# A change to a kernel

A Trainium2 kernel in Tile. Each change is traced through the code before it is run; then its result is given, and at the end why.

## The inputs

From the reference program:

~~~python
D_MODEL = 1024
BATCH = 1
SEQ = 1024
DEPTH = 1
DEC_BATCH = 8
DEC_SEQ = 1
PAST_LEN = 256
PAGE_SIZE = 128
HEAD_DIM = 64
HPG = 4
GROUPS = ((128, 1), (512, 4), (2048, 16))
N_HEADS = len(GROUPS) * HPG
ATTN_W = N_HEADS * HEAD_DIM
ATTN_OUT_W = HPG * HEAD_DIM
D_CONV = D_MODEL
CONV_K = 31
D_FF = int(math.ceil(8 * D_MODEL / 3 / 256)) * 256
D_PLE = 256
N_BUCKETS = 32
MAX_DIST = 2048
BLK = 128
EPS = 1e-6
NEG = -1e30
SCALE = HEAD_DIM ** -0.5
IN_SPLITS = (ATTN_W, 2 * ATTN_W, 3 * ATTN_W, 3 * ATTN_W + 2 * D_CONV)
IN_W = 3 * ATTN_W + 2 * D_CONV + 2 * D_MODEL
kernel_name = 'hybrid_dilated_attn_conformer_conv_decoder_step'
_drawn_inputs = setup_inputs
def setup_inputs(seed: int = 0) -> dict:
    key = jax.random.key(seed)
    ks = jax.random.split(key, 32)
    f32 = jnp.float32
    def nrm(k, shape, scale):
        return scale * jax.random.normal(k, shape, f32)
    def gain(k, shape):
        return 1.0 + 0.05 * jax.random.normal(k, shape, f32)
    cl = [min(w, PAST_LEN) for (w, _) in GROUPS]
    return {
        'x_prompt': nrm(ks[0], (BATCH, SEQ, D_MODEL), 1.0),
        'x_sample': nrm(ks[1], (DEC_BATCH, DEC_SEQ, D_MODEL), 1.0),
        'p_prompt': nrm(ks[2], (DEPTH, BATCH, SEQ, D_PLE), 1.0),
        'p_sample': nrm(ks[3], (DEPTH, DEC_BATCH, DEC_SEQ, D_PLE), 1.0),
        'cache_kv_w128': nrm(ks[4], (DEPTH, DEC_BATCH, cl[0], 2, HPG, HEAD_DIM), 1.0),
        'cache_kv_w512': nrm(ks[5], (DEPTH, DEC_BATCH, cl[1], 2, HPG, HEAD_DIM), 1.0),
        'cache_kv_w2048': nrm(ks[6], (DEPTH, DEC_BATCH, cl[2], 2, HPG, HEAD_DIM), 1.0),
        'state_conv': nrm(ks[7], (DEPTH, DEC_BATCH, CONV_K - 1, D_CONV), 0.5),
        'rel_bias': nrm(ks[8], (N_BUCKETS, N_HEADS), 0.5),
        'norm_mix_pre': gain(ks[9], (DEPTH, D_MODEL)),
        'w_in': nrm(ks[10], (DEPTH, D_MODEL, IN_W), D_MODEL ** -0.5),
        'conv_w': nrm(ks[11], (DEPTH, CONV_K, D_CONV), CONV_K ** -0.5),
        'conv_b': nrm(ks[12], (DEPTH, D_CONV), 0.02),
        'conv_ln_g': gain(ks[13], (DEPTH, D_CONV)),
        'conv_ln_b': nrm(ks[14], (DEPTH, D_CONV), 0.02),
        'w_conv_out': nrm(ks[15], (DEPTH, D_CONV, D_MODEL), D_CONV ** -0.5),
        'w_attn_out': nrm(ks[16], (DEPTH, ATTN_OUT_W, D_MODEL), ATTN_OUT_W ** -0.5),
        'w_out': nrm(ks[17], (DEPTH, D_MODEL, D_MODEL), D_MODEL ** -0.5),
        'norm_mix_post': gain(ks[18], (DEPTH, D_MODEL)),
        'norm_ffn_pre': gain(ks[19], (DEPTH, D_MODEL)),
        'w_ffn_in': nrm(ks[20], (DEPTH, D_MODEL, 2 * D_FF), D_MODEL ** -0.5),
        'w_ffn_out': nrm(ks[21], (DEPTH, D_FF, D_MODEL), D_FF ** -0.5),
        'norm_ffn_post': gain(ks[22], (DEPTH, D_MODEL)),
        'ple_norm': gain(ks[23], (DEPTH, D_MODEL)),
        'w_ple_gate': nrm(ks[24], (DEPTH, D_MODEL, D_MODEL), D_MODEL ** -0.5),
        'w_ple_proj': nrm(ks[25], (DEPTH, D_PLE, D_MODEL), D_PLE ** -0.5),
    }
def setup_inputs(seed=0):
    import zlib
    import numpy as np
    out = dict(_drawn_inputs(seed))
    spreads = {}
    factors = {'conv_ln_b': 3.47, 'ple_norm': 23.245}
    for name, (base, spread) in spreads.items():
        noise = np.random.default_rng([zlib.crc32(name.encode()), seed]).standard_normal(out[name].shape)
        drawn = base * np.exp(spread * noise) if base else spread * noise
        out[name] = jnp.asarray(drawn.astype(out[name].dtype))
    for name, factor in factors.items():
        out[name] = (out[name] * factor).astype(out[name].dtype)
    return out
~~~

## The kernel

This version passes the check below. Parts that the changes do not touch are left out, as marked.

~~~python
from collections import deque
from contextlib import ExitStack
import numpy as np
import concourse.bass as bass
import concourse.tile as tile
from concourse import mybir
from concourse._compat import with_exitstack
from concourse.masks import make_identity
F32 = mybir.dt.float32
F32R = mybir.dt.float32r
AF = mybir.ActivationFunctionType
ALU = mybir.AluOpType
AX = mybir.AxisListType
P = 128
S = 1024
NS = 8
T = S + NS
D = 1024
KT = D // P
DFF = 2816
EPS = 1e-6
NEG = -1e30
GROUPS = ((128, 1), (512, 4), (2048, 16))
CH = ((0, 384), (384, 384), (768, 264))
CW = 384
SLOT = 1056
NSLOT = 33
NRAW = 3
NSPL = 4
HID = (2, 4, 4, 4, 4, 4)
@with_exitstack
def decoder_step(ctx: ExitStack, tc: tile.TileContext, ins, outs):
    nc = tc.nc
    PSUM = bass.MemoryType.PSUM
    def pool(name, bufs, space=None):
        if space is None:
            return ctx.enter_context(tc.tile_pool(name=name, bufs=bufs))
        return ctx.enter_context(tc.tile_pool(name=name, bufs=bufs, space=space))
    const = pool("const", 1)
    actp = pool("actp", NSLOT)
    rawp = pool("rawp", NRAW)
    splp = pool("splp", NSPL)
    scp = pool("scp", 6)
    rlp = pool("rlp", 4)
    colp = pool("colp", 4)
    dram = pool("dram", 1, bass.MemoryType.DRAM)
    psg = pool("psg", 3, PSUM)
    psa = pool("psa", 1, PSUM)
    uid = [0]
    def nm(s):
        uid[0] += 1
        return f"{s}_{uid[0]}"
    def act(s, dt=F32):
        return actp.tile([P, SLOT], dt, tag="act", name=nm(s))
    def sc(s, shape=(P, 512)):
        return scp.tile(list(shape), F32, tag="sc", name=nm(s))
    def rl(s):
        return rlp.tile([P, CW], F32, tag="rl", name=nm(s))
    def bank():
        return psg.tile([P, 512], F32, tag="g", name=nm("g"))
    ALLM = ["m", "S0", "S1", "PT", "O"]
    mtags = deque(ALLM)
    def misc():
        nonlocal mtags
        mtags.rotate(-1)
        return psa.tile([P, 512], F32, tag=mtags[-1], name=nm("m"))
    V, A, G, TE, SY = nc.vector, nc.scalar, nc.gpsimd, nc.tensor, nc.sync
# ... lines 68 to 70 left out
    w_in, w_conv_out, w_out = ins["w_in"], ins["w_conv_out"], ins["w_out"]
# ... lines 72 to 76 left out
    def scratch(name, shape):
        return dram.tile(list(shape), F32, name=name)
# ... lines 79 to 82 left out
    d_x1 = scratch("d_x1", (KT, P, T))
# ... lines 84 to 86 left out
    ident = const.tile([P, P], F32, name="ident")
    make_identity(nc, ident)
    ones1 = const.tile([P, 1], F32, name="ones1")
    V.memset(ones1, 1.0)
    onesD = const.tile([P, P], F32, name="onesD")
    V.memset(onesD, 1.0 / D)
    mhalf = const.tile([P, 4], F32, name="mhalf")
    V.memset(mhalf, -0.5)
    ysp = const.tile([P, KT, NS], F32, name="ysp")
    taps = const.tile([P, KT, 31], F32, name="taps")
    vecs = const.tile([P, 8, KT], F32, name="vecs")
    NMs = [const.tile([P, 32], F32, name=f"nm{g}") for g in range(3)]
    Ls = [const.tile([P, 32], F32, name=f"l{g}") for g in range(3)]
    osm = const.tile([P, 2, NS], F32, name="osm")
    cc = const.tile([P, 44], F32, name="cc")
    (V_MIXPRE, V_CONVB, V_LNG, V_LNB, V_MIXPOST, V_FFNPRE, V_FFNPOST, V_PLE) = range(8)
    wq = []
    wt = {}
    w_emitted = [0, 0]
    def w_cols(w, c0, nk=KT):
        wq.append((w[c0 // P], nk))
        return len(wq) - 1
    def w_rows(w, k):
        wq.append((w[k * P:(k + 1) * P, :].rearrange("p (f m) -> p f m", m=P), 8))
        return len(wq) - 1
    raws = {}
    def ensure(i, ahead=2):
        i = min(i, len(wq) - 1)
        while w_emitted[0] <= min(i + ahead, len(wq) - 1):
            j = w_emitted[0]
            src, n = wq[j]
            r = rawp.tile([P, 8, P], F32, tag="raw", name=nm("raw"))
            SY.dma_start(r[:, :n], src)
            raws[j] = r
            w_emitted[0] += 1
            if w_emitted[0] - w_emitted[1] >= NRAW or w_emitted[1] <= i:
                split_next(i)
        while w_emitted[1] <= i:
            split_next(i)
    def split_next(i):
        j = w_emitted[1]
        if j > i or j not in raws:
            return
        r = raws.pop(j)
        n = wq[j][1]
        sp = splp.tile([P, 2, 8, P], F32R, tag="spl", name=nm("spl"))
        A.activation(sp[:, 0, :n], r[:, :n], AF.Copy)
        V.tensor_sub(sp[:, 1, :n], r[:, :n], sp[:, 0, :n].bitcast(F32))
        wt[j] = sp
        w_emitted[1] += 1
    def W(i):
        return wt[i]
    bg = deque()
    def pump(n):
        while n > 0 and bg:
            try:
                next(bg[0])
                n -= 1
            except StopIteration:
                bg.popleft()
    def drain_bg():
        pump(10 ** 9)
    def mm3(ps, n, hi_w, lo_w, xh, xl, first, last):
        TE.matmul(ps, hi_w, xh, start=first, stop=False)
        TE.matmul(ps, hi_w, xl, start=False, stop=False)
        TE.matmul(ps, lo_w, xh, start=False, stop=last)
    def gemm_bank(wi, xs, c, nk=KT):
        t0, n = CH[c]
        ps = bank()
        sp = W(wi)
        for k in range(nk):
            xh, xl = xs[k]
            mm3(ps[:, :n], n, sp[:, 0, k], sp[:, 1, k],
                xh[:, t0:t0 + n], xl[:, t0:t0 + n], k == 0, k == nk - 1)
        return ps
    def gemm_bank_rows(wis, f, xs, c):
        t0, n = CH[c]
        ps = bank()
        nk = len(wis)
        for k in range(nk):
            xh, xl = xs[k]
            sp = W(wis[k])
            mm3(ps[:, :n], n, sp[:, 0, f], sp[:, 1, f],
                xh[:, t0:t0 + n], xl[:, t0:t0 + n], k == 0, k == nk - 1)
        return ps
    def split_to(src, hi, lo, c):
        t0, n = CH[c]
        A.activation(hi[:, t0:t0 + n], src, AF.Copy)
        V.tensor_sub(lo[:, t0:t0 + n], src, hi[:, t0:t0 + n].bitcast(F32))
    def tok_blocks(c):
        n = CH[c][1]
        return [(b, b * P, min(P, n - b * P)) for b in range((n + P - 1) // P)]
    def token_rstd(acc, c):
        ps = misc()
        for b, o, n in tok_blocks(c):
            TE.transpose(ps[:n, o:o + P], acc[:, o:o + n], ident)
        cs = colp.tile([P, 3], F32, tag="col", name=nm("cs"))
        pv = ps[:, :CW].rearrange("p (b f) -> p b f", f=P)
        if c == 2:
            V.memset(cs, 1.0)
            V.tensor_reduce(cs[:, :2], pv[:, :2], axis=AX.X, op=ALU.add)
            V.tensor_reduce(cs[:NS, 2:3], pv[:NS, 2:3], axis=AX.X, op=ALU.add)
        else:
            V.tensor_reduce(cs, pv, axis=AX.X, op=ALU.add)
        r0 = colp.tile([P, 3], F32, tag="col", name=nm("r0"))
        V.tensor_scalar(r0, cs, 1.0 / D, EPS, op0=ALU.mult, op1=ALU.add)
        r1 = colp.tile([P, 3], F32, tag="col", name=nm("r1"))
        G.tensor_tensor(r1, r0, mhalf[:, :3], op=ALU.pow)
        return r1
    def bcast_cols(r1, c):
        rb = misc()
        for b, o, n in tok_blocks(c):
            TE.matmul(rb[:, o:o + n], r1[:n, b:b + 1].to_broadcast([n, P]), ident[:n, :n],
                      start=True, stop=True)
        return rb
    class SumSq:
        def __init__(self, c, slot=False):
            self.n, self.acc = CH[c][1], [None, None]
            self.pair = act("acc") if slot else None
        def add(self, f, src):
            n, e = self.n, f % 2
            if self.acc[e] is None:
                self.acc[e] = rl("acc") if self.pair is None else self.pair[:, e * CW:(e + 1) * CW]
                A.activation(self.acc[e][:, :n], src, AF.Square)
                return
            sq = sc("sq")
            A.activation(sq[:, :n], src, AF.Square)
            (G if e else V).tensor_add(self.acc[e][:, :n], self.acc[e][:, :n], sq[:, :n])
        def total(self):
            n = self.n
            V.tensor_add(self.acc[0][:, :n], self.acc[0][:, :n], self.acc[1][:, :n])
            return self.acc[0]
    def split_alt(src, hi, lo, c, f):
        t0, n = CH[c]
        A.activation(hi[:, t0:t0 + n], src, AF.Copy)
        (G if f % 2 else V).tensor_sub(lo[:, t0:t0 + n], src, hi[:, t0:t0 + n].bitcast(F32))
    def chunk_slots(name):
        sl = [act(name) for _ in range(4)]
        return sl, [sl[f // 2][:, f % 2 * CW:(f % 2 + 1) * CW] for f in range(KT)]
    def load_chunk(sl, src, c):
        t0, n = CH[c]
        for i, s in enumerate(sl):
            SY.dma_start(s[:, :2 * CW].rearrange("p (f t) -> p f t", t=CW)[:, :, :n],
                         src[2 * i:2 * i + 2, :, t0:t0 + n].rearrange("f p t -> p f t"))
    wi_pp = [w_rows(w_ple_proj, k) for k in range(2)]
    U0 = 2304
    wi_gate, wi_a, wi_qkv = {}, {}, {}
    triples = [(g, hp) for g in range(3) for hp in range(2)]
    for i in range(KT):
        wi_gate[i] = w_cols(w_in, U0 + D + i * P)
        wi_a[i] = w_cols(w_in, U0 + i * P)
        if i < 6:
            g, hp = triples[i]
            for j in range(3):
                wi_qkv[i, j] = w_cols(w_in, j * 768 + g * 256 + hp * P)
    wi_gB = [w_cols(w_in, U0 + 3 * D + i * P) for i in range(KT)]
    wi_gA = [w_cols(w_in, U0 + 2 * D + i * P) for i in range(KT)]
    wi_A = [w_rows(w_attn_out, k) for k in range(2)]
    wi_C = [w_cols(w_conv_out, i * P) for i in range(KT)]
    wi_O = [w_cols(w_out, i * P) for i in range(KT)]
    wi_ff = []
    h0 = 0
    for G_ in HID:
        gu = []
        for j in range(0, G_, 2):
            gu.append([(w_cols(w_ffn_in, (h0 + j + e) * P), w_cols(w_ffn_in, DFF + (h0 + j + e) * P))
                       for e in range(2)])
        wi_ff.append((gu, [w_rows(w_ffn_out, h0 + j) for j in range(G_)]))
        h0 += G_
    wi_P = [w_cols(w_ple_gate, i * P) for i in range(KT)]
    pin = [act("pT") for _ in range(2)]
    for k in range(2):
        SY.dma_start(pin[k][:, :T], pT_in[k])
    ensure(1, 0)
    SY.dma_start(vecs, ins["vecs"])
    def vec(v, f):
        return vecs[:, v, f:f + 1]
    xin = {}
    def load_x(c):
        xin[c] = chunk_slots("xin")
        load_chunk(xin[c][0], xT_in, c)
    load_x(0)
    ensure(2, 0)
    load_x(1)
    SY.dma_start(cc, ins["cc"])
    SY.dma_start(taps, ins["taps"])
    pTs = [(act("pTh", F32R), act("pTl", F32R)) for _ in range(2)]
    for c in range(3):
        t0, n = CH[c]
        for k in range(2):
            split_alt(pin[k][:, t0:t0 + n], pTs[k][0], pTs[k][1], c, k)
    hs = [(act("hh", F32R), act("hl", F32R)) for _ in range(KT)]
    def first_norm():
        for c in range(3):
            n = CH[c][1]
            xs = xin[c][1]
            sq = SumSq(c)
            for f in range(KT):
                sq.add(f, xs[f][:, :n])
# ... lines 286 to 303 left out
        t0, n = CH[c]
# ... lines 305 to 314 left out
    def setup():
# ... lines 316 to 338 left out
        tab = colp.tile([33, 12], F32, tag="tab", name="tab", bufs=1)
# ... lines 340 to 371 left out
        for half in range(2):
# ... lines 373 to 375 left out
            for s8 in range(8):
                s = half * 8 + s8
                g = (0,) * 8 + (1,) * 4 + (2, 0, 1, 2)
                TE.matmul(ps[:, s8 * 4:s8 * 4 + 4], oh[:33, s8 * P:(s8 + 1) * P],
                          tab[:, g[s] * 4:g[s] * 4 + 4], start=True, stop=True)
            V.tensor_copy(sbias[:, half * 32:(half + 1) * 32], ps[:, :32])
            yield
    biases = []
    sbias = const.tile([P, 64], F32, name="sbias")
    ys = [None] * KT
    ysum = [None]
    def conv(ct, z, t38):
        ya = act("y")
        yb = act("yb")
        V.tensor_scalar(ya[:, :S], z[:, 0:S], taps[:, ct, 0:1], vec(V_CONVB, ct), op0=ALU.mult, op1=ALU.add)
        yield
        V.tensor_scalar(yb[:, :S], z[:, 1:1 + S], taps[:, ct, 1:2], None, op0=ALU.mult)
        yield
        for j in range(2, 31):
            y = yb if j % 2 else ya
            V.scalar_tensor_tensor(y[:, :S], z[:, j:j + S], taps[:, ct, j:j + 1], y[:, :S],
                                   op0=ALU.mult, op1=ALU.add)
            yield
        V.tensor_add(ya[:, :S], ya[:, :S], yb[:, :S])
        V.scalar_tensor_tensor(ya[:, S:T], t38[:, 30:38], taps[:, ct, 30:31], ysp[:, ct],
                               op0=ALU.mult, op1=ALU.add)
        ys[ct] = ya
        if ct == 1:
            ysum[0] = act("ysum")
            G.tensor_add(ysum[0][:, :T], ys[0][:, :T], ya[:, :T])
        elif ct > 1:
            G.tensor_add(ysum[0][:, :T], ysum[0][:, :T], ya[:, :T])
        yield
    def pos_views(dst, src, g, t0, n):
        npr = min(n, S - t0)
        if g == 0:
            yield dst[:, t0:t0 + npr], src[:, :npr]
        elif g == 1:
            l0, nl = t0 // 4, npr // 4
            yield (dst[:, :S].rearrange("p (r l) -> p l r", r=4)[:, l0:l0 + nl, :],
                   src[:, :npr].rearrange("p (l r) -> p l r", r=4))
        else:
            l0, nl = t0 // 16, npr // 16
            dv = dst[:, :S].rearrange("p (j r i l) -> p l j i r", j=2, r=4, i=2)
            sv = src[:, :npr].rearrange("p (l j i r) -> p l j i r", j=2, i=2, r=4)
            for i in range(2):
                yield dv[:, l0:l0 + nl, :, i, :], sv[:, :, :, i, :]
        if npr < n:
            yield dst[:, S:T], src[:, npr:n]
    def stat_col(g, blk, head):
        if g == 0:
            return blk * 4 + head
        if g == 1:
            return (blk % 2) * 16 + head * 4 + blk // 2
        return (blk // 4) * 16 + head * 4 + blk % 4
    def o_view(o, g, blk):
        if g == 0:
            return o[:, blk * P:(blk + 1) * P]
        if g == 1:
            r, half = blk // 2, blk % 2
            return o[:, :S].rearrange("p (l r) -> p r l", r=4)[:, r, half * P:(half + 1) * P]
        j, r = blk // 4, blk % 4
        return o[:, :S].rearrange("p (l j i r) -> p j r i l", j=2, i=2, r=4)[:, j, r]
    def attn_steps(g, hp, qT, kT, vtok, oT, release):
        for blk in range(8):
# ... lines 441 to 443 left out
            def qk(blk=blk, prev=prev, ko=ko, st=st):
                k0 = (blk - 1) * P if prev else blk * P
                nk = 256 - ko
                sp = [psa.tile([P, 512], F32, tag=f"S{h}", name=nm("S")) for h in range(2)]
# ... lines 448 to 464 left out
            def pt(prev=prev, st=st):
                ps = psa.tile([P, 512], F32, tag="PT", name=nm("PT"))
# ... lines 467 to 478 left out
            def pv(blk=blk, prev=prev, st=st):
                ps = psa.tile([P, 512], F32, tag="O", name=nm("O"))
# ... lines 481 to 494 left out
    flight = deque()
    def attn_slot():
        new = steps.popleft() if steps else None
        if len(flight) > 1 and flight[1] is not None:
            flight[1][2]()
        if len(flight) > 1:
            flight.pop()
        if new is not None:
            new[0]()
        if flight and flight[0] is not None:
            flight[0][1]()
        flight.appendleft(new)
    def attn_busy():
        return bool(steps) or any(f is not None for f in flight)
    def qkv_out(i, j, src, dstT):
        g, hp = triples[i]
        ps = misc()
# ... lines 512 to 522 left out
    def kv_prompt_out(g, hp, dst, srcT):
        d = dst[g][hp]
        if g == 0:
            SY.dma_start(d, srcT[:, S - P:S])
        elif g == 1:
            SY.dma_start(d.rearrange("p (r l) -> p r l", r=4),
                         srcT[:, :S].rearrange("p (r l) -> p r l", r=4)[:, :, P:])
        else:
            SY.dma_start(d, srcT[:, :S])
    def to_tok(srcT, name):
        tok = act(name)
        for b0 in range(0, 8, 4):
            ps = misc()
            for e in range(4):
                TE.transpose(ps[:, e * P:(e + 1) * P], srcT[:, (b0 + e) * P:(b0 + e + 1) * P], ident)
            V.tensor_copy(tok[:, b0 * P:(b0 + 4) * P], ps)
        return tok
    held = {}
    def triple_bank(i, j, c):
        g, hp = triples[i]
        t0, n = CH[c]
        if c == 0:
            held[j] = act("qkv"[j] + "T")
        ps = gemm_bank(wi_qkv[i, j], hs, c)
        for dst, src in pos_views(held[j], ps, g, t0, n):
            A.activation(dst, src, AF.Copy, scale=0.125 if j == 0 else 1.0)
    def triple_done(i):
        g, hp = triples[i]
        qT, kT, vT = held[0], held[1], held[2]
        for j in range(3):
            qkv_out(i, j, None, held[j])
        vtok = to_tok(vT, "vtok")
        kv_prompt_out(g, hp, vTo, vT)
        kv_prompt_out(g, hp, kTo, kT)
        oT = act("oT")
        attn_steps(g, hp, qT, kT, vtok, oT, None)
    ohl = []
    def sample_attention():
        qkv = act("sq")
        SY.dma_start(qkv[:, :768], d_qkv[:, 0, :])
        score = colp.tile([P, 16, 4], F32, tag="score", name="score", bufs=1)
# ... lines 564 to 567 left out
        def load_kv(qi, t):
            kt = act("skv")
            kv = kt[:, :1024].rearrange("p (s f) -> p s f", s=4)
            if qi < 2:
                SY.dma_start(kv, c0[:, qi * 4:(qi + 1) * 4, t, :])
            elif qi == 2:
                SY.dma_start(kv, c1[:, :, 0, t, :])
            else:
                SY.dma_start(kv[:, 0], c2[:, 0, t, :])
                SY.dma_start(kt[:, 256:1024], d_qkv[:, 1 + t, :])
            return kt, kv
        def qv(g):
            return qkv[:, g * 256:(g + 1) * 256].rearrange("p (s f) -> p s f", s=1)
# ... lines 581 to 595 left out
        mx = colp.tile([P, 4], F32, tag="smx", name="smx", bufs=1)
        V.tensor_reduce(mx, score.rearrange("p s h -> p h s"), axis=AX.X, op=ALU.max)
        ps = misc()
        TE.transpose(ps[:4, :P], mx, ident)
        m4 = colp.tile([4, NS], F32, tag="m4", name="m4", bufs=1)
        V.tensor_reduce(m4, ps[:4, :P].rearrange("h (b k) -> h b k", k=16), axis=AX.X, op=ALU.max)
        m4x = colp.tile([4, NS, 16], F32, tag="m4x", name="m4x", bufs=1)
        V.tensor_copy(m4x, m4.rearrange("h (b o) -> h b o", o=1).to_broadcast([4, NS, 16]))
        ps = misc()
        TE.transpose(ps[:, :4], m4x.rearrange("h b k -> h (b k)"), ident[:4, :4])
        yield
        mb = colp.tile([P, 1, 4], F32, tag="mb", name="mb", bufs=1)
# ... lines 608 to 610 left out
        l4 = colp.tile([P, 4], F32, tag="l4", name="l4", bufs=1)
# ... lines 612 to 627 left out
        ps = misc()
# ... lines 629 to 633 left out
        rd = colp.tile([P, 16], F32, tag="srd", name="srd", bufs=1)
# ... lines 635 to 637 left out
    def combine():
# ... lines 639 to 643 left out
        for which, src in ((0, NMs), (1, Ls)):
# ... lines 645 to 667 left out
            if which == 0:
                M = act("cM")
# ... lines 670 to 687 left out
        fv = M[:16, 256:1024]
# ... lines 689 to 691 left out
        for hp in range(2):
# ... lines 693 to 712 left out
            V.tensor_copy(o3[0][:, S:T], osm[:, hp])
            hi, lo = act("oh", F32R), act("ol", F32R)
            A.activation(hi[:, :T], o3[0][:, :T], AF.Copy)
            V.tensor_sub(lo[:, :T], o3[0][:, :T], hi[:, :T].bitcast(F32))
            ohl.append((hi, lo))
            yield
    bg.append(setup())
    mtags = deque(["m"])
    for i in range(KT):
        sig = []
        for c in range(3):
            ensure(wi_gate[i] + (2 if c else 1))
            t0, n = CH[c]
            ps = gemm_bank(wi_gate[i], hs, c)
            s = rl("sg")
            A.activation(s[:, :n], ps[:, :n], AF.Sigmoid)
            sig.append(s)
            if i >= 6:
                attn_slot()
            pump(3)
        z = act("z")
        G.memset(z[:, :30], 0.0)
        t38 = colp.tile([P, 38], F32, tag="t38", name=nm("t38"), bufs=3)
        for c in range(3):
            ensure(wi_a[i] + 2)
            t0, n = CH[c]
            ps = gemm_bank(wi_a[i], hs, c)
            npr = min(n, S - t0)
            V.tensor_mul(z[:, 30 + t0:30 + t0 + npr], ps[:, :npr], sig[c][:, :npr])
            if c == 2:
                V.tensor_mul(t38, ps[:, 226:264], sig[c][:, 226:264])
            attn_slot()
            pump(2)
        ps = misc()
        TE.transpose(ps[:38, :P], t38, ident)
        r = sc("zrow", (38, P))
        V.tensor_copy(r, ps[:38, :P])
        SY.dma_start(cvp[:, i * P:(i + 1) * P], r[:30, :])
        SY.dma_start(cvs[:, 29, i * P:(i + 1) * P], r[30:38, :])
        bg.append(conv(i, z, t38))
        if i < 6:
            for j in range(3):
                for c in range(3):
                    ensure(wi_qkv[i, j] + 2)
                    triple_bank(i, j, c)
                    attn_slot()
                    pump(3)
            while attn_busy():
                attn_slot()
            triple_done(i)
        if i == 5:
            bg.append(sample_attention())
    while attn_busy():
        attn_slot()
    def layer_norm():
        for c in range(3):
            t0, n = CH[c]
            mb = misc()
            TE.matmul(mb[:, :n], onesD, ysum[0][:, t0:t0 + n], start=True, stop=True)
            sq = SumSq(c)
            for f in range(KT):
                yv = ys[f][:, t0:t0 + n]
                V.tensor_sub(yv, yv, mb[:, :n])
                sq.add(f, yv)
                if f % 2:
                    yield
            r1 = token_rstd(sq.total(), c)
            yield
            rb = bcast_cols(r1, c)
            for f in range(KT):
                yv = ys[f][:, t0:t0 + n]
                V.scalar_tensor_tensor(yv, yv, vec(V_LNG, f), rb[:, :n], op0=ALU.mult, op1=ALU.mult)
                s = sc("sw")
                A.activation(s[:, :n], yv, AF.Sigmoid, bias=vec(V_LNB, f))
                V.scalar_tensor_tensor(yv, yv, vec(V_LNB, f), s[:, :n], op0=ALU.add, op1=ALU.mult)
                yield
    bg.append(combine())
    bg.append(layer_norm())
    for wis, dst in ((wi_gB, d_gB), (wi_gA, d_gA)):
        for i in range(KT):
            for c in range(3):
                ensure(wis[i] + 2)
                t0, n = CH[c]
                ps = gemm_bank(wis[i], hs, c)
                s = rl("sg")
                A.activation(s[:, :n], ps[:, :n], AF.Sigmoid)
                SY.dma_start(dst[i, :, t0:t0 + n], s[:, :n])
                pump(4)
    drain_bg()
    ss = [(act("sh", F32R), act("sl", F32R)) for _ in range(KT)]
    def swish():
        for c in range(3):
            t0, n = CH[c]
            for f in range(KT):
                split_alt(ys[f][:, t0:t0 + n], ss[f][0], ss[f][1], c, f)
                yield
    bg.append(swish())
    ensure(wi_A[1])
    for c in range(3):
        t0, n = CH[c]
        for f in range(KT):
            ga = rl("ga")
            SY.dma_start(ga[:, :n], d_gA[f, :, t0:t0 + n])
            ps = gemm_bank_rows(wi_A, f, ohl, c)
            o = sc("mA")
            V.tensor_mul(o[:, :n], ps[:, :n], ga[:, :n])
            SY.dma_start(d_mA[f, :, t0:t0 + n], o[:, :n])
            pump(1)
    drain_bg()
    def blocks(wis, fn, per=4):
        for b0 in range(0, len(wis), per):
            blk = wis[b0:b0 + per]
            for c in range(3):
                for e, wi in enumerate(blk):
                    if c == 0:
                        ensure(wi, 2)
                    fn(b0 + e, wi, c)
                    if c == 2:
                        ensure(blk[0] + per + e, 2)
    mixs = [(act("mh", F32R), act("ml", F32R)) for _ in range(KT)]
    def c_bank(f, wi, c):
        t0, n = CH[c]
        gb, ma = rl("gb"), rl("ma")
        SY.dma_start(gb[:, :n], d_gB[f, :, t0:t0 + n])
        SY.dma_start(ma[:, :n], d_mA[f, :, t0:t0 + n])
        ps = gemm_bank(wi, ss, c)
        V.tensor_mul(gb[:, :n], ps[:, :n], gb[:, :n])
        V.tensor_add(gb[:, :n], gb[:, :n], ma[:, :n])
        split_to(gb[:, :n], mixs[f][0], mixs[f][1], c)
    blocks(wi_C, c_bank)
    chains = []
    def tick():
        for ch in list(chains):
            ch[1] -= 1
            if ch[1] <= 0:
                try:
                    ch[1] = next(ch[0])
                except StopIteration:
                    chains.remove(ch)
    def norm_chain(c, ms, sq, v_post, d_res, v_pre, dsts, d_save):
        t0, n = CH[c]
        sl, res = chunk_slots("res")
        load_chunk(sl, d_res, c)
        yield 1
        r1 = token_rstd(sq.total(), c)
        yield 1
        rb = bcast_cols(r1, c)
        sq2 = SumSq(c, True)
        for f in range(KT):
            mv = ms[f][:, t0:t0 + n]
            V.scalar_tensor_tensor(mv, mv, vec(v_post, f), rb[:, :n], op0=ALU.mult, op1=ALU.mult)
            V.tensor_add(mv, mv, res[f][:, :n])
            sq2.add(f, mv)
            if d_save is not None:
                SY.dma_start(d_save[f, :, t0:t0 + n], mv)
            if f % 4 == 3:
                yield 1
        r1 = token_rstd(sq2.total(), c)
        yield 1
        rb = bcast_cols(r1, c)
        for f in range(KT):
            hf = sc("hf")
            V.scalar_tensor_tensor(hf[:, :n], ms[f][:, t0:t0 + n], vec(v_pre, f), rb[:, :n],
                                   op0=ALU.mult, op1=ALU.mult)
            split_alt(hf[:, :n], dsts[f][0], dsts[f][1], c, f)
            if f % 4 == 3:
                yield 1
    ms = [act("mo") for _ in range(KT)]
    accs = [None] * 3
    def o_bank(f, wi, c):
        t0, n = CH[c]
        if f == 0:
            accs[c] = SumSq(c, True)
        ps = gemm_bank(wi, mixs, c)
        A.activation(ms[f][:, t0:t0 + n], ps[:, :n], AF.Copy)
        accs[c].add(f, ms[f][:, t0:t0 + n])
        tick()
        if f == KT - 1:
            chains.append([norm_chain(c, ms, accs[c], V_MIXPOST, xT_in, V_FFNPRE, mixs, d_x1), 0])
    blocks(wi_O, o_bank)
    h2 = mixs
    def cache_copies():
        for g in range(3):
            Lg = caches[g].shape[1]
            for b in range(NS):
                SY.dma_start(kvs[g][b, :Lg - 1].rearrange("s t h d -> s (t h d)"),
                             caches[g][b, 1:].rearrange("s t h d -> s (t h d)"))
                yield 4
        for b in range(NS):
            SY.dma_start(cvs[b, :29, :], state[b, 1:, :])
            yield 4
    chains.append([cache_copies(), 40])
    hid = [(act("uh", F32R), act("ul", F32R)) for _ in range(4)]
    fac = [act("fa") for _ in range(KT)]
    for gi, (gu, wo) in enumerate(wi_ff):
        nh = len(wo)
        for pi, pairs in enumerate(gu):
            nxt = gu[pi + 1][0][0] if pi + 1 < len(gu) else wo[0]
            for c in range(3):
                t0, n = CH[c]
                for e, (wg, wu) in enumerate(pairs):
                    if c == 0:
                        ensure(wg, 2)
                    ps = gemm_bank(wg, h2, c)
                    tick()
                    s = rl("sl")
                    A.activation(s[:, :n], ps[:, :n], AF.Silu)
                    if c == 0:
                        ensure(wu, 2)
                    if c == 2:
                        ensure(nxt + 2 * e, 2)
                    ps = gemm_bank(wu, h2, c)
                    tick()
                    V.tensor_mul(s[:, :n], ps[:, :n], s[:, :n])
                    hh, hl = hid[pi * 2 + e]
                    split_to(s[:, :n], hh, hl, c)
                    if c == 2:
                        ensure(nxt + 2 * e + 1, 2)
        last = gi == len(wi_ff) - 1
        for c in range(3):
            t0, n = CH[c]
            for f in range(KT):
                if c == 0 and f == 0:
                    ensure(wo[-1], 2)
                ps = gemm_bank_rows(wo, f, hid[:nh], c)
                fv = fac[f][:, t0:t0 + n]
                if gi == 0:
                    V.tensor_copy(fv, ps[:, :n])
                else:
                    V.tensor_add(fv, fv, ps[:, :n])
                if last:
                    if f == 0:
                        accs[c] = SumSq(c, True)
                    accs[c].add(f, fv)
                    if f % 2:
                        tick()
                    if f == KT - 1:
                        chains.append([norm_chain(c, fac, accs[c], V_FFNPOST, d_x1, V_PLE, h2, None), 0])
    def p_bank(f, wi, c):
        t0, n = CH[c]
        pp = rl("ppr")
        SY.dma_start(pp[:, :n], d_pp[f, :, t0:t0 + n])
        ps = gemm_bank(wi, h2, c)
        tick()
        g = sc("pg")
        A.activation(g[:, :n], ps[:, :n], AF.Sigmoid)
        V.tensor_mul(g[:, :n], g[:, :n], pp[:, :n])
        yv = fac[f][:, t0:t0 + n]
        V.tensor_add(yv, yv, g[:, :n])
        SY.dma_start(yT[f, :, t0:t0 + n], yv)
    blocks(wi_P, p_bank)
def _t5_bucket(dist):
    n_b, max_d = 32, 2048
    dist = np.asarray(dist).astype(np.int32)
    ex = n_b // 2
    d = np.maximum(dist, 1).astype(np.float32)
    large = ex + np.floor(np.log(d / ex) / np.log(max_d / ex) * (n_b - ex)).astype(np.int32)
    large = np.minimum(large, n_b - 1)
    return np.where(dist < ex, dist, large).astype(np.int32)
def _constants():
    oh = np.zeros((32, 3, 130), np.float32)
    for g, (win, dil) in enumerate(GROUPS):
        for i in range(129):
            oh[int(_t5_bucket((128 - i) * dil)), g, i] = 1.0
# ... lines 977 to 1002 left out
_INS = ['x_prompt', 'x_sample', 'p_prompt', 'p_sample', 'cache_kv_w128', 'cache_kv_w512', 'cache_kv_w2048',
# ... lines 1004 to 1006 left out
_TILED = ('w_in', 'w_conv_out', 'w_out', 'w_ffn_in', 'w_ple_gate')
_VECS = ('norm_mix_pre', 'conv_b', 'conv_ln_g', 'conv_ln_b', 'norm_mix_post', 'norm_ffn_pre',
         'norm_ffn_post', 'ple_norm')
_OUTS = {'yT': (KT, P, T), 'kT0': (2, P, 128), 'kT1': (2, P, 512), 'kT2': (2, P, 1024),
# ... lines 1011 to 1029 left out
def _rows(k, v, g):
    n = k.shape[2]
    r = np.stack([k.reshape(256, n).T, v.reshape(256, n).T], 1)
    if g == 1:
        r = r.reshape(4, n // 4, 2, 256).swapaxes(0, 1)
    elif g == 2:
        r = r.reshape(2, 4, 2, n // 16, 2, 256).transpose(3, 0, 2, 1, 4, 5)
    return np.ascontiguousarray(r).reshape(1, 1, n, 2, 4, 64)
def kernel(**inputs):
    import concourse.bacc as _bacc
    import concourse.tile as _tile
    from concourse.bass_utils import run_bass_kernel_spmd as _run
    nc = _bacc.Bacc("TRN2", target_bir_lowering=False, num_devices=1)
    laid = _lay_out({n: np.asarray(inputs[n]) for n in _INS})
    arrays, ins, outs = {}, {}, {}
    for name, a in laid.items():
        arrays[f"in_{name}_dram"] = a
        ins[name] = nc.dram_tensor(f"in_{name}_dram", a.shape, mybir.dt.from_np(a.dtype), kind="ExternalInput").ap()
    for name, shape in _OUTS.items():
        outs[name] = nc.dram_tensor(f"out_{name}_dram", shape, F32, kind="ExternalOutput").ap()
    for n in ('kT', 'vT', 'kvs'):
        outs[n] = [outs[f"{n}{g}"] for g in range(3)]
    with _tile.TileContext(nc, schedule_with_timeline_sim=True) as tc:
        decoder_step(tc, ins, outs)
    res = _run(nc, [arrays], core_ids=[0]).results[0]
    o = {n: np.asarray(res[f"out_{n}_dram"]) for n in _OUTS}
    y = np.ascontiguousarray(o['yT'].reshape(D, T).T)
    kvp = [_rows(o[f'kT{g}'], o[f'vT{g}'], g) for g in range(3)]
    return (y[:S].reshape(1, S, D), y[S:].reshape(NS, 1, D), *kvp, o['cvp'].reshape(1, 1, 30, D),
            *(o[f'kvs{g}'][None] for g in range(3)), o['cvs'][None])
~~~

## The check

Each version is built for the chip and then run in the instruction-level simulator with its race detector on. The run must end, and the outputs must be finite and agree with the reference within bounds. A version can fail by a data race, a semaphore race, a deadlock, NaN or inf, wrong values, a read of memory that it has not written, or a refusal by the build. The simulator fills memory that was never written with NaN and refuses most reads of bytes that still belong to an earlier tile. Tile gives a tile its slot at its first write; tiles of one tag take their slots in the order in which the code first writes them, while other ready work may be reordered; a deadlock over slots is found when the kernel is built.

## Change 1, to the kernel above

~~~diff
--- before.py
+++ after.py
@@ -24,10 +24,12 @@
 CH = ((0, 384), (384, 384), (768, 264))
 CW = 384
 SLOT = 1056
-NSLOT = 33
+NSLOT = 42
 NRAW = 3
-NSPL = 4
-HID = (2, 4, 4, 4, 4, 4)
+LOW = 0
+BUD = 3.2
+CYCLES = [("u", 0), ("u", 1)] + [x for i in range(6) for x in (("t", i), ("u", i + 2))]
+HID = (4, 4, 4, 4, 4, 2)
 @with_exitstack
 def decoder_step(ctx: ExitStack, tc: tile.TileContext, ins, outs):
     nc = tc.nc
@@ -39,8 +41,7 @@
     const = pool("const", 1)
     actp = pool("actp", NSLOT)
     rawp = pool("rawp", NRAW)
-    splp = pool("splp", NSPL)
-    scp = pool("scp", 6)
+    scp = pool("scp", 5)
     rlp = pool("rlp", 4)
     colp = pool("colp", 4)
     dram = pool("dram", 1, bass.MemoryType.DRAM)
@@ -110,40 +111,34 @@
         wq.append((w[k * P:(k + 1) * P, :].rearrange("p (f m) -> p f m", m=P), 8))
         return len(wq) - 1
     raws = {}
-    def ensure(i, ahead=2):
+    def ensure(i):
         i = min(i, len(wq) - 1)
-        while w_emitted[0] <= min(i + ahead, len(wq) - 1):
-            j = w_emitted[0]
-            src, n = wq[j]
-            r = rawp.tile([P, 8, P], F32, tag="raw", name=nm("raw"))
-            SY.dma_start(r[:, :n], src)
-            raws[j] = r
-            w_emitted[0] += 1
-            if w_emitted[0] - w_emitted[1] >= NRAW or w_emitted[1] <= i:
-                split_next(i)
         while w_emitted[1] <= i:
-            split_next(i)
-    def split_next(i):
-        j = w_emitted[1]
-        if j > i or j not in raws:
-            return
-        r = raws.pop(j)
-        n = wq[j][1]
-        sp = splp.tile([P, 2, 8, P], F32R, tag="spl", name=nm("spl"))
-        A.activation(sp[:, 0, :n], r[:, :n], AF.Copy)
-        V.tensor_sub(sp[:, 1, :n], r[:, :n], sp[:, 0, :n].bitcast(F32))
-        wt[j] = sp
-        w_emitted[1] += 1
+            while w_emitted[0] < min(w_emitted[1] + NRAW, len(wq)):
+                j = w_emitted[0]
+                src, n = wq[j]
+                r = rawp.tile([P, 8 * P], F32, tag="raw", name=nm("raw"))
+                SY.dma_start(r[:, :n * P].rearrange("p (k m) -> p k m", m=P), src)
+                raws[j] = r
+                w_emitted[0] += 1
+            j = w_emitted[1]
+            r, n = raws.pop(j), wq[j][1]
+            hi, lo = act("wh", F32R), act("wl", F32R)
+            A.activation(hi[:, :n * P], r[:, :n * P], AF.Copy)
+            V.tensor_sub(lo[:, :n * P], r[:, :n * P], hi[:, :n * P].bitcast(F32))
+            wt[j] = tuple(x[:, :n * P].rearrange("p (k m) -> p k m", m=P) for x in (hi, lo))
+            w_emitted[1] += 1
     def W(i):
         return wt[i]
     bg = deque()
-    def pump(n):
-        while n > 0 and bg:
+    def pump(us):
+        tc.cur_priority += LOW
+        while us > 0 and bg:
             try:
-                next(bg[0])
-                n -= 1
+                us -= next(bg[0]) or 1.0
             except StopIteration:
                 bg.popleft()
+        tc.cur_priority -= LOW
     def drain_bg():
         pump(10 ** 9)
     def mm3(ps, n, hi_w, lo_w, xh, xl, first, last):
@@ -156,7 +151,7 @@
         sp = W(wi)
         for k in range(nk):
             xh, xl = xs[k]
-            mm3(ps[:, :n], n, sp[:, 0, k], sp[:, 1, k],
+            mm3(ps[:, :n], n, sp[0][:, k], sp[1][:, k],
                 xh[:, t0:t0 + n], xl[:, t0:t0 + n], k == 0, k == nk - 1)
         return ps
     def gemm_bank_rows(wis, f, xs, c):
@@ -166,7 +161,7 @@
         for k in range(nk):
             xh, xl = xs[k]
             sp = W(wis[k])
-            mm3(ps[:, :n], n, sp[:, 0, f], sp[:, 1, f],
+            mm3(ps[:, :n], n, sp[0][:, f], sp[1][:, f],
                 xh[:, t0:t0 + n], xl[:, t0:t0 + n], k == 0, k == nk - 1)
         return ps
     def split_to(src, hi, lo, c):
@@ -232,10 +227,11 @@
     U0 = 2304
     wi_gate, wi_a, wi_qkv = {}, {}, {}
     triples = [(g, hp) for g in range(3) for hp in range(2)]
-    for i in range(KT):
-        wi_gate[i] = w_cols(w_in, U0 + D + i * P)
-        wi_a[i] = w_cols(w_in, U0 + i * P)
-        if i < 6:
+    for kind, i in CYCLES:
+        if kind == "u":
+            wi_gate[i] = w_cols(w_in, U0 + D + i * P)
+            wi_a[i] = w_cols(w_in, U0 + i * P)
+        else:
             g, hp = triples[i]
             for j in range(3):
                 wi_qkv[i, j] = w_cols(w_in, j * 768 + g * 256 + hp * P)
@@ -257,7 +253,7 @@
     pin = [act("pT") for _ in range(2)]
     for k in range(2):
         SY.dma_start(pin[k][:, :T], pT_in[k])
-    ensure(1, 0)
+    ensure(1)
     SY.dma_start(vecs, ins["vecs"])
     def vec(v, f):
         return vecs[:, v, f:f + 1]
@@ -266,7 +262,7 @@
         xin[c] = chunk_slots("xin")
         load_chunk(xin[c][0], xT_in, c)
     load_x(0)
-    ensure(2, 0)
+    ensure(2)
     load_x(1)
     SY.dma_start(cc, ins["cc"])
     SY.dma_start(taps, ins["taps"])
@@ -388,14 +384,14 @@
         ya = act("y")
         yb = act("yb")
         V.tensor_scalar(ya[:, :S], z[:, 0:S], taps[:, ct, 0:1], vec(V_CONVB, ct), op0=ALU.mult, op1=ALU.add)
-        yield
+        yield 0.7
         V.tensor_scalar(yb[:, :S], z[:, 1:1 + S], taps[:, ct, 1:2], None, op0=ALU.mult)
-        yield
+        yield 0.7
         for j in range(2, 31):
             y = yb if j % 2 else ya
             V.scalar_tensor_tensor(y[:, :S], z[:, j:j + S], taps[:, ct, j:j + 1], y[:, :S],
                                    op0=ALU.mult, op1=ALU.add)
-            yield
+            yield 1.2
         V.tensor_add(ya[:, :S], ya[:, :S], yb[:, :S])
         V.scalar_tensor_tensor(ya[:, S:T], t38[:, 30:38], taps[:, ct, 30:31], ysp[:, ct],
                                op0=ALU.mult, op1=ALU.add)
@@ -405,7 +401,7 @@
             G.tensor_add(ysum[0][:, :T], ys[0][:, :T], ya[:, :T])
         elif ct > 1:
             G.tensor_add(ysum[0][:, :T], ysum[0][:, :T], ya[:, :T])
-        yield
+        yield 1.3
     def pos_views(dst, src, g, t0, n):
         npr = min(n, S - t0)
         if g == 0:
@@ -718,23 +714,21 @@
             yield
     bg.append(setup())
     mtags = deque(["m"])
-    for i in range(KT):
+    def u_pair(i):
         sig = []
         for c in range(3):
-            ensure(wi_gate[i] + (2 if c else 1))
+            ensure(wi_gate[i] + 1)
             t0, n = CH[c]
             ps = gemm_bank(wi_gate[i], hs, c)
             s = rl("sg")
             A.activation(s[:, :n], ps[:, :n], AF.Sigmoid)
             sig.append(s)
-            if i >= 6:
-                attn_slot()
-            pump(3)
+            pump(BUD)
         z = act("z")
         G.memset(z[:, :30], 0.0)
-        t38 = colp.tile([P, 38], F32, tag="t38", name=nm("t38"), bufs=3)
+        t38 = colp.tile([P, 38], F32, tag="t38", name=nm("t38"), bufs=4)
         for c in range(3):
-            ensure(wi_a[i] + 2)
+            ensure(wi_a[i] + 1)
             t0, n = CH[c]
             ps = gemm_bank(wi_a[i], hs, c)
             npr = min(n, S - t0)
@@ -742,7 +736,7 @@
             if c == 2:
                 V.tensor_mul(t38, ps[:, 226:264], sig[c][:, 226:264])
             attn_slot()
-            pump(2)
+            pump(BUD)
         ps = misc()
         TE.transpose(ps[:38, :P], t38, ident)
         r = sc("zrow", (38, P))
@@ -750,18 +744,20 @@
         SY.dma_start(cvp[:, i * P:(i + 1) * P], r[:30, :])
         SY.dma_start(cvs[:, 29, i * P:(i + 1) * P], r[30:38, :])
         bg.append(conv(i, z, t38))
-        if i < 6:
-            for j in range(3):
-                for c in range(3):
-                    ensure(wi_qkv[i, j] + 2)
-                    triple_bank(i, j, c)
-                    attn_slot()
-                    pump(3)
-            while attn_busy():
+    def triple(i):
+        for j in range(3):
+            for c in range(3):
+                ensure(wi_qkv[i, j] + 1)
+                triple_bank(i, j, c)
                 attn_slot()
-            triple_done(i)
+                pump(BUD)
+        while attn_busy():
+            attn_slot()
+        triple_done(i)
         if i == 5:
             bg.append(sample_attention())
+    for kind, i in CYCLES:
+        (u_pair if kind == "u" else triple)(i)
     while attn_busy():
         attn_slot()
     def layer_norm():
@@ -791,13 +787,13 @@
     for wis, dst in ((wi_gB, d_gB), (wi_gA, d_gA)):
         for i in range(KT):
             for c in range(3):
-                ensure(wis[i] + 2)
+                ensure(wis[i] + 1)
                 t0, n = CH[c]
                 ps = gemm_bank(wis[i], hs, c)
                 s = rl("sg")
                 A.activation(s[:, :n], ps[:, :n], AF.Sigmoid)
                 SY.dma_start(dst[i, :, t0:t0 + n], s[:, :n])
-                pump(4)
+                pump(BUD)
     drain_bg()
     ss = [(act("sh", F32R), act("sl", F32R)) for _ in range(KT)]
     def swish():
@@ -819,16 +815,16 @@
             SY.dma_start(d_mA[f, :, t0:t0 + n], o[:, :n])
             pump(1)
     drain_bg()
-    def blocks(wis, fn, per=4):
+    def blocks(wis, fn, per):
         for b0 in range(0, len(wis), per):
             blk = wis[b0:b0 + per]
             for c in range(3):
                 for e, wi in enumerate(blk):
                     if c == 0:
-                        ensure(wi, 2)
+                        ensure(wi + (1 if e + 1 < per else 0))
                     fn(b0 + e, wi, c)
                     if c == 2:
-                        ensure(blk[0] + per + e, 2)
+                        ensure(blk[-1] + 1 + min(e, 3))
     mixs = [(act("mh", F32R), act("ml", F32R)) for _ in range(KT)]
     def c_bank(f, wi, c):
         t0, n = CH[c]
@@ -839,7 +835,7 @@
         V.tensor_mul(gb[:, :n], ps[:, :n], gb[:, :n])
         V.tensor_add(gb[:, :n], gb[:, :n], ma[:, :n])
         split_to(gb[:, :n], mixs[f][0], mixs[f][1], c)
-    blocks(wi_C, c_bank)
+    blocks(wi_C, c_bank, 4)
     chains = []
     def tick():
         for ch in list(chains):
@@ -851,17 +847,19 @@
                     chains.remove(ch)
     def norm_chain(c, ms, sq, v_post, d_res, v_pre, dsts, d_save):
         t0, n = CH[c]
-        sl, res = chunk_slots("res")
-        load_chunk(sl, d_res, c)
         yield 1
         r1 = token_rstd(sq.total(), c)
         yield 1
         rb = bcast_cols(r1, c)
-        sq2 = SumSq(c, True)
+        sq2 = SumSq(c)
         for f in range(KT):
             mv = ms[f][:, t0:t0 + n]
+            if f % 2 == 0:
+                res = act("res")
+                SY.dma_start(res[:, :2 * CW].rearrange("p (f t) -> p f t", t=CW)[:, :, :n],
+                             d_res[f:f + 2, :, t0:t0 + n].rearrange("f p t -> p f t"))
             V.scalar_tensor_tensor(mv, mv, vec(v_post, f), rb[:, :n], op0=ALU.mult, op1=ALU.mult)
-            V.tensor_add(mv, mv, res[f][:, :n])
+            V.tensor_add(mv, mv, res[:, f % 2 * CW:f % 2 * CW + n])
             sq2.add(f, mv)
             if d_save is not None:
                 SY.dma_start(d_save[f, :, t0:t0 + n], mv)
@@ -882,14 +880,14 @@
     def o_bank(f, wi, c):
         t0, n = CH[c]
         if f == 0:
-            accs[c] = SumSq(c, True)
+            accs[c] = SumSq(c)
         ps = gemm_bank(wi, mixs, c)
         A.activation(ms[f][:, t0:t0 + n], ps[:, :n], AF.Copy)
         accs[c].add(f, ms[f][:, t0:t0 + n])
         tick()
         if f == KT - 1:
             chains.append([norm_chain(c, ms, accs[c], V_MIXPOST, xT_in, V_FFNPRE, mixs, d_x1), 0])
-    blocks(wi_O, o_bank)
+    blocks(wi_O, o_bank, 8)
     h2 = mixs
     def cache_copies():
         for g in range(3):
@@ -904,50 +902,55 @@
     chains.append([cache_copies(), 40])
     hid = [(act("uh", F32R), act("ul", F32R)) for _ in range(4)]
     fac = [act("fa") for _ in range(KT)]
-    for gi, (gu, wo) in enumerate(wi_ff):
-        nh = len(wo)
+    def gu_pair(pi, e, wg, wu, c):
+        t0, n = CH[c]
+        ps = gemm_bank(wg, h2, c)
+        tick()
+        s = sc("sl")
+        A.activation(s[:, :n], ps[:, :n], AF.Silu)
+        ps = gemm_bank(wu, h2, c)
+        tick()
+        V.tensor_mul(s[:, :n], ps[:, :n], s[:, :n])
+        hh, hl = hid[pi * 2 + e]
+        split_to(s[:, :n], hh, hl, c)
+    def ffn_out(gi, wo, f, c):
+        t0, n = CH[c]
+        ps = gemm_bank_rows(wo, f, hid[:len(wo)], c)
+        fv = fac[f][:, t0:t0 + n]
+        if gi == 0:
+            V.tensor_copy(fv, ps[:, :n])
+        else:
+            V.tensor_add(fv, fv, ps[:, :n])
+        if f % 2:
+            tick()
+    for gi, (gu, wo) in enumerate(wi_ff[:-1]):
         for pi, pairs in enumerate(gu):
             nxt = gu[pi + 1][0][0] if pi + 1 < len(gu) else wo[0]
             for c in range(3):
-                t0, n = CH[c]
                 for e, (wg, wu) in enumerate(pairs):
                     if c == 0:
-                        ensure(wg, 2)
-                    ps = gemm_bank(wg, h2, c)
-                    tick()
-                    s = rl("sl")
-                    A.activation(s[:, :n], ps[:, :n], AF.Silu)
-                    if c == 0:
-                        ensure(wu, 2)
+                        ensure(wu + (1 if e == 0 else 0))
+                    gu_pair(pi, e, wg, wu, c)
                     if c == 2:
-                        ensure(nxt + 2 * e, 2)
-                    ps = gemm_bank(wu, h2, c)
-                    tick()
-                    V.tensor_mul(s[:, :n], ps[:, :n], s[:, :n])
-                    hh, hl = hid[pi * 2 + e]
-                    split_to(s[:, :n], hh, hl, c)
-                    if c == 2:
-                        ensure(nxt + 2 * e + 1, 2)
-        last = gi == len(wi_ff) - 1
+                        ensure(nxt + 2 * e + 1)
+        ensure(wo[-1])
         for c in range(3):
+            for f in range(KT):
+                ffn_out(gi, wo, f, c)
+        ensure(wo[-1] + 3)
+    gu, wo = wi_ff[-1]
+    gi = len(wi_ff) - 1
+    for c in range(3):
+        for e, (wg, wu) in enumerate(gu[0]):
+            ensure(wu + 1)
+            gu_pair(0, e, wg, wu, c)
+        ensure(wo[-1] + 1)
+        accs[c] = SumSq(c)
+        for f in range(KT):
+            ffn_out(gi, wo, f, c)
             t0, n = CH[c]
-            for f in range(KT):
-                if c == 0 and f == 0:
-                    ensure(wo[-1], 2)
-                ps = gemm_bank_rows(wo, f, hid[:nh], c)
-                fv = fac[f][:, t0:t0 + n]
-                if gi == 0:
-                    V.tensor_copy(fv, ps[:, :n])
-                else:
-                    V.tensor_add(fv, fv, ps[:, :n])
-                if last:
-                    if f == 0:
-                        accs[c] = SumSq(c, True)
-                    accs[c].add(f, fv)
-                    if f % 2:
-                        tick()
-                    if f == KT - 1:
-                        chains.append([norm_chain(c, fac, accs[c], V_FFNPOST, d_x1, V_PLE, h2, None), 0])
+            accs[c].add(f, fac[f][:, t0:t0 + n])
+        chains.append([norm_chain(c, fac, accs[c], V_FFNPOST, d_x1, V_PLE, h2, None), 0])
     def p_bank(f, wi, c):
         t0, n = CH[c]
         pp = rl("ppr")
@@ -960,7 +963,7 @@
         yv = fac[f][:, t0:t0 + n]
         V.tensor_add(yv, yv, g[:, :n])
         SY.dma_start(yT[f, :, t0:t0 + n], yv)
-    blocks(wi_P, p_bank)
+    blocks(wi_P, p_bank, 8)
 def _t5_bucket(dist):
     n_b, max_d = 32, 2048
     dist = np.asarray(dist).astype(np.int32)
@@ -1049,7 +1052,7 @@
         outs[name] = nc.dram_tensor(f"out_{name}_dram", shape, F32, kind="ExternalOutput").ap()
     for n in ('kT', 'vT', 'kvs'):
         outs[n] = [outs[f"{n}{g}"] for g in range(3)]
-    with _tile.TileContext(nc, schedule_with_timeline_sim=True) as tc:
+    with _tile.TileContext(nc) as tc:
         decoder_step(tc, ins, outs)
     res = _run(nc, [arrays], core_ids=[0]).results[0]
     o = {n: np.asarray(res[f"out_{n}_dram"]) for n in _OUTS}
~~~

### Trace

1. The diff in order.
 - Constants: NSLOT 33→42, NSPL gone, LOW/BUD/CYCLES added, HID (2,4,4,4,4,4)→(4,4,4,4,4,2).
 - `splp` removed; `scp` 6→5.
 - `ensure`: split weights become two `act` tiles, `hi` and `lo`, of tag "act"; raw tiles become flat [P,1024].
 - `pump` counts microseconds; conv yields floats; GEMM helpers index `sp[0]`, `sp[1]`.
 - Weight queue follows CYCLES; the main loop becomes `u_pair`/`triple`; `t38` bufs 3→4.
 - `blocks` takes `per`: 4 for C, 8 for O and P.
 - `norm_chain`: one `res` act tile per two f; `SumSq(c)` now on tag "rl".
 - FFN: `gu_pair`, `ffn_out`, and a last group looped with c outermost.
 - The timeline-sim option is dropped.

2. Space, in bytes per partition. actp 42·4224=177408, rawp 3·4096=12288, scp 5·2048=10240, rlp 4·1536=6144: 206080. Printed const tiles, padded to 32 B, are about 3872, and printed colp tiles about 1792 (t38 is 4·160=640). The sum is about 211744. The Trainium skill gives 224−16, about 208 KiB. About 1 KiB remains. Some colp and const lines may lie in setup, sample_attention and combine, which are partly left out. The printed lines fit.

3. Does the raw ring stall? `while w_emitted[0] < min(w_emitted[1] + NRAW, len(wq))` emits raw j only when j−3 is already split. First trip: raws 0,1,2, split 0, raw 3, split 1. Raw 3 reuses raw 0, whose two readers were written earlier. Shapes agree: 1024 of 1056 columns are written by ACT `Copy` and DVE `tensor_sub`, then viewed as [P,k,128]. Every read column is written.

4. Does the queue order match use? CYCLES is u0,u1,t0,u2,…,t5,u7, used for both the `w_cols` calls and the loop. wi_a[7]+1 is wi_gB[0], and wi_gA[7]+1 is wi_A[0]. `ensure` splits everything up to the index, so each `W(i)` exists before its read.

5. Can t38 or the conv backlog jam? `us -= next(bg[0]) or 1.0` with 3.2 and steps of 1.2 makes three steps a pump. A u plus a t gives 15 pumps, 45 steps, against 32 yields of a conv. Before t38_4 is written there are over 50 pumps, so conv 0 is finished unless setup's hidden yields are very many. Four buffers cover this.

6. Tag "rl" now carries the accumulators. In O, chunk 1 writes accs[1] at f=0 and f=1. The tick at f=1 runs `token_rstd(sq.total(), c)` of chain 0, ending accs[0]; the tick at f=2 starts sq2 with two tiles. Two plus two is 4, the pool size. sq2 ends at the f=4 tick. The FFN's `s` moved to `sc`, so it takes no rl slot.

7. Tag "act", counted in code order: a tile is live if first written and still to be accessed. C phase, second block: ss 16 + mixs 16 + four weights 8 = 40. After e=0 at c=2, C4's pair is replaced by O0's: still 40. O phase: mixs 16 + ms 8 + eight weights 16 = 40, plus one `res` = 41. These fit in 42, with one slot over.

8. First FFN group: chain 2 must write h2 chunk 2 before the c=2 GEMM. `gu_pair` ticks twice; c=0 and c=1 give 8 ticks, and the seventh writes the last four hf. Closed by that count. Slots at `res`: h2 16 + ms 8 + hid 2 + weights 8 + res 1 = 35, and 36 once hid holds 4 and `res` is gone. `ffn_out` of a four-wide group: h2 16 + hid 8 + fac 8 + wo 8 = 40.

9. Last group, HID=2, c outermost. At c=0: `ensure(wu + 1)` for e=0 and e=1 brings in wg0,wu0,wg1,wu1 and wo0. Then `ensure(wo[-1] + 1)` brings in wo1 and wi_P[0], since wi_P is queued directly after the last `w_ffn_out` rows. All four gate/up weights and both wo are read again at c=1 and c=2. Live tiles:
 - h2 16, read by gu for c=1,2 and by `p_bank`;
 - fac 8, used until `p_bank`;
 - hid[0], hid[1] 4, written and read for c=1,2 (hid[2], hid[3] ended with the previous group);
 - gate/up weights 4·2=8, wo 2·2=4, wi_P[0] 2.
 The sum is 16+8+4+8+4+2=42: every slot.

10. Does another act tile come before any of these ends? After c=0, `chains.append([norm_chain(c, fac, ...), 0])`. In c=1, e=0 ticks twice: the first `yield 1`, then `token_rstd`. At e=1 the tick after `gemm_bank(wg, h2, c)` reaches `res = act("res")` and its `SY.dma_start`. That is a 43rd tile. All 42 holders have accesses later in the code, at c=2 or in `p_bank`.

11. Could ready work run ahead and free a slot? The nearest candidates are the gate/up weights, each last read in a c=2 GEMM. After the blocked `res`, chain 0 does `V.tensor_add(mv, mv, res[...])`, and from f=2 `sq2.add` writes an "sc" tile from such an mv. The "sl" tile of c=1, e=1 is an `sc` tile coded after that tick, so its first write must follow those blocked ones. Without it Silu cannot read its bank, hid[1] chunk 1 is not written, and c=1's `ffn_out` matmuls, which read it, cannot start. Banks of tag "g" are first written in code order with three slots, so c=2's GEMMs lie behind those eight `ffn_out` banks. No weight reaches its last read. The wait closes: res → slot → c=2 GEMM → g banks of c=1 → hid → sl → sq → res.

12. Could wi_P[0] be without a slot then? Its split is coded in `ensure` at c=0, before `res`, so it is placed earlier by the tag's order. It holds hi and lo until the P block.

13. Remaining places. P phase with per=8: h2 16 + fac 8 + weights 16 + res 1 = 41, which fits but comes too late. Operands of the new instructions are SBUF or PSUM on ACT and DVE; GpSimd gets only SBUF tiles in `SumSq` and `split_alt`. `tc.cur_priority` changes by 0.

14. Weighing. The hidden const and colp lines leave a small chance of a space refusal, which cannot be shown. The slot cycle in the last FFN group follows from printed lines alone and does not depend on the schedule: 43 live tiles on 42 slots. The forecast is a deadlock over "act" slots, found when the kernel is built.

Verdict before the run: it deadlocks (chance of passing: 6 in 100).

### Result

The version deadlocked.

~~~text
DeadlockException: Deadlock detected!
Tile res_2048_15256 (needed by I-15257, InstDMACopy from kernel.py::859) is waiting for a slot of tag 'act' of pool 'actp' (bufs=42); all of that tag's slots are held by fa_1490_9447, fa_1491_9448, fa_1492_9449, fa_1493_9450, fa_1494_9451, fa_1495_9452, fa_1496_9453, fa_1497_9454, mh_1218_7581, mh_1220_7583, mh_1222_7585, mh_1224_7587, mh_1226_7589, mh_1228_7591, mh_1230_7593, mh_1232_7595, ml_1219_7582, ml_1221_7584, ml_1223_7586, ml_1225_7588, ml_1227_7590, ml_1229_7592, ml_1231_7594, ml_1233_7596, uh_1482_9439, uh_1484_9441, ul_1483_9440, ul_1485_9442, wh_1997_14925, wh_2000_14931, wh_2003_ [cut]
Tile raw_2149_15807 (needed by I-15808, InstDMACopy from kernel.py::121) is waiting for a slot of tag 'raw' of pool 'rawp' (bufs=3); all of that tag's slots are held by raw_2017_15063, raw_2020_15069, raw_2143_15769.
Tile g_2064_15342 (needed by I-15343, InstMatmult from kernel.py::145) is waiting for a slot of tag 'g' of pool 'psg' (bufs=3); all of that tag's slots are held by g_2046_15227, g_2055_15280, g_2062_15332.
If the tiles on a line above must be live at the same time, raise bufs= for their tag or give some of them another tag.
  line 1055, in kernel: with _tile.TileContext(nc) as tc:
~~~

## Trying a fix

Steps 9 and 10 found it: `res_2048_15256`, line 859, is the 43rd tile; the line `bufs=42` prints 28 `fa`, `mh`, `ml`, `uh`, `ul` holders before its cut. Only wi_P[0]'s pair is unused before the P block, so `ensure(wo[-1] + 1)` should stop at `wo[-1]`.

~~~diff
--- before.py
+++ after.py
@@ -945,5 +945,5 @@
             ensure(wu + 1)
             gu_pair(0, e, wg, wu, c)
-        ensure(wo[-1] + 1)
+        ensure(wo[-1])
         accs[c] = SumSq(c)
         for f in range(KT):
~~~

The last group now holds 16+8+4+8+4 = 40 tiles, so `res` makes 41 of 42. `blocks` splits wi_P[0] and wi_P[1] before the first P bank; its later peak is 16+8+16+1 = 41. Chain 2's accumulators plus `ppr` take at most three of four `rl` tiles, and each chain ends before the next needs the misc bank. No space is added. Left-out allocations, or a race or wrong value hidden by the deadlock, remain the risk. Chance of passing: 88 in 100.

The patched version passed the check.

The run confirms that the patched version builds and passes in the simulator; it was not run on a chip. It does not measure slot peaks. The patch cures the fault and gives up the early split of `wi_P[0]`, now left to `blocks`. "its later peak is 16+8+16+1 = 41" is false: chunk 2's last `res` comes with five `wi_P` pairs split, so the peak is 16+8+16 = 40. No printed line shows another place to mend.

## Why change 1 failed

Tile gives a slot at a tile's first write, in code order, and takes it back only after the last access. A tile that is prefetched long before its use therefore counts in full. Before the change split weights lay in `splp`, so none held an "act" slot, and all gate/up GEMMs of the last group were coded before its first chain. A `res` waiting for a slot could not hold those GEMMs back.

On a chip. The build stops while the instructions are being ordered, so no program exists and nothing reaches a chip.

The trace in hindsight. The forecast before the change was run was right. Steps 9 and 10 decided it, with the cycle of step 11.

Step 11 is false in "c=1's `ffn_out` matmuls, which read it, cannot start". Counting names from `res_2048` makes `g_2062` the f=0 `ffn_out` bank of c=1. It holds a slot, so its first matmul, on `hid[0]`, was placed; the k=1 matmuls, on `hid[1]`, are the ones stuck. The cycle stands.

Step 9 is false in "`ensure(wu + 1)` for e=0 and e=1 brings in wg0,wu0,wg1,wu1 and wo0". `ensure(wo[-1] + 3)` of the group before already split the first three; the count is unchanged.

Step 13's 41 for the P phase counts too many. The `res` tiles of chunk 2 fall in the ticks at f=2 and f=3 of c=0, before the last three `wi_P` pairs are split. The phase still fits, and the patched version passed.

Step 2's hidden const and colp lines stayed a guess; the patched version, which needs the same space, was not refused.

To carry over. When weight tiles move into a shared slot tag and a loop keeps them to its last pass, count the live tiles at each prefetch. Include the tile that an interleaved chain requests before any holder's last access.
